# A change to a kernel

A Trainium2 kernel in raw Bass. Each change is traced through the code before it is run; then its result is given, and at the end why.

## The inputs

From the reference program:

~~~python
D_MODEL = 1024
BATCH = 1
SEQ = 128
DEPTH = 2
DEC_BATCH = 1
DEC_SEQ = 512
PAST_LEN = 256
GRID_W = 64
HEAD_DIM = 64
RET_HEADS = 4
RWKV_HEADS = 8
MLSTM_HEADS = 4
RET_W = RET_HEADS * HEAD_DIM
RWKV_W = RWKV_HEADS * HEAD_DIM
MLSTM_W = MLSTM_HEADS * HEAD_DIM
MIX_W = RET_W + RWKV_W + MLSTM_W
RWKV_DECAY_RANK = 64
RWKV_A_RANK = 64
RWKV_GATE_RANK = 128
MLSTM_GATES = 2 * 2 * MLSTM_HEADS
RET_IN = 4 * RET_W
RWKV_IN = 3 * RWKV_W + RWKV_DECAY_RANK + RWKV_A_RANK + RWKV_GATE_RANK
MLSTM_IN = 4 * MLSTM_W + MLSTM_GATES
IN_COLS = RET_IN + RWKV_IN + MLSTM_IN
CHUNK = 128
ROPE_BASE = 10000.0
PEER_HEADS = 8
PEER_NKEYS = 128
PEER_EXPERTS = PEER_NKEYS * PEER_NKEYS
PEER_QDIM = 256
PEER_HALF = PEER_QDIM // 2
PEER_TOPK = 16
PEER_BLOCK = 128
DEEPNORM_ALPHA = (2 * DEPTH) ** 0.25
DEEPNORM_BETA = (8 * DEPTH) ** -0.25
LN_EPS = 1e-5
kernel_name = 'hybrid_ret_rwkv7_mlstm_peer_dit_step'
~~~

The reference program's inputs, by name, type and shape:

~~~text
x_prompt: float32 [1, 128, 1024]
x_sample: float32 [1, 512, 1024]
c: float32 [1, 1024]
state_ret: float32 [1, 2, 2, 4, 64, 64]
state_rwkv: float32 [1, 2, 2, 8, 64, 64]
state_mlstm_c: float32 [1, 2, 2, 4, 64, 64]
state_mlstm_n: float32 [1, 2, 2, 4, 64]
state_mlstm_m: float32 [1, 2, 2, 4]
c_ctx: float32 [1024]
w_mod: float32 [2, 1024, 6144]
b_mod: float32 [2, 6144]
w_in: float32 [2, 1024, 3856]
w_out: float32 [2, 1024, 1024]
ret_decay: float32 [2, 2, 4]
ret_gn: float32 [2, 2, 256]
rwkv_mu: float32 [2, 1792]
rwkv_w0: float32 [2, 2, 512]
rwkv_w_up: float32 [2, 2, 64, 512]
rwkv_a0: float32 [2, 2, 512]
rwkv_a_up: float32 [2, 2, 64, 512]
rwkv_g_up: float32 [2, 128, 512]
rwkv_kk: float32 [2, 512]
rwkv_ka: float32 [2, 512]
rwkv_rk: float32 [2, 512]
rwkv_gn: float32 [2, 2, 512]
mlstm_conv: float32 [2, 3, 512]
mlstm_gate_bias: float32 [2, 2, 2, 4]
mlstm_gn: float32 [2, 2, 256]
ln1: float32 [2, 2, 1024]
ln2: float32 [2, 2, 1024]
peer_wq: float32 [2, 1024, 2048]
peer_keys: float32 [2, 8, 2, 128, 128]
peer_u: float32 [2, 16384, 1024]
peer_v: float32 [2, 16384, 1024]
~~~

## The kernel

This version passes the check below. Parts that the changes do not touch are left out, as marked.

~~~python
from contextlib import ExitStack
import concourse.bass as bass
from concourse import mybir
P = 128
D_MODEL = 1024
KC = D_MODEL // P
NT = 5
TOK = NT * P
LAT = TOK - P
HT = TOK // 2
DEPTH = 2
HD = 64
# ... lines 13 to 31 left out
AX = mybir.AxisListType.X
ds = bass.ds
# ... lines 34 to 38 left out
    def inc(self, ins):
        self.n += 1
        ins.then_inc(self.sem, 1)
    def sync(self):
        self.eng.wait_ge(self.sem, self.n)
# ... lines 44 to 56 left out
    def sb(self, name, shape, dt=F32):
        return tile(self.nc, self.ctx, name, shape, dt)
# ... lines 59 to 62 left out
def bc(ap, axis, n):
    v = ap.unsqueeze(axis)
    shape = list(v.shape)
    shape[axis] = n
    return v.to_broadcast(shape)
# ... lines 68 to 82 left out
def build(nc, D):
    with ExitStack() as ctx:
        def sb(name, shape, dt=F32):
            return tile(nc, ctx, name, shape, dt)
        PS = ctx.enter_context(nc.psum_tensor("PS", [P, 8, 512], F32))
        ident = sb("ident", [P, P])
        ones = sb("ones", [P, P])
# ... lines 90 to 92 left out
        X = D["x_work"]
        load_all(nc, [(ident[:], D["c_ident"]), (ones[:], D["c_ones"]), (selc[:], D["c_selc"]), (X, D["x"])])
        with nc.Fori(0, DEPTH) as layer:
            modulation(nc, D, layer, modT, grow, PS, ident)
            with ExitStack() as mixer:
                def mb(name, shape, dt=F32):
                    return tile(nc, mixer, name, shape, dt)
                B = {"chan": mb("chan", [P, CT, COLS]),
# ... lines 101 to 128 left out
        S = ph.sem
# ... lines 130 to 188 left out
        S = ph.sem
# ... lines 190 to 237 left out
def project_in(nc, D, layer, hh, hl, B, PS):
    chan, tokm, prm = B["chan"], B["tokm"], B["prm"]
    NCH, TW = 8, TM // 8
    with Phase(nc, "prm_loaded pads_zero wa_loaded wb_loaded ta_loaded tb_loaded hi_ready split acc_ready acc_read tacc_ready tacc_read") as ph:
        S = ph.sem
# ... lines 243 to 248 left out
        with nc.Block() as block:
            @block.sync
            def _(sp):
                with sp.Fori(0, CT // 2) as i:
                    for b in range(2):
                        sp.wait_ge(S("split"), i * 2 + b + 1)
                        sp.dma_start(wt[:, b], of_layer(of_layer(D["w_ch"], layer), i * 2 + b)).then_inc(S(WL[b]), 16)
                w_tm = of_layer(D["w_tm"], layer)
                for i in range(NCH):
                    if i >= 2:
                        sp.wait_ge(S("split"), CT + 1 + i)
# ... lines 260 to 263 left out
            def _(act):
                act.sem_inc(S("acc_ready"), 2)
                with act.Fori(0, CT // 2) as i:
                    for b in range(2):
                        act.wait_ge(S(WL[b]), i * 16 + 16)
                        act.wait_ge(S("acc_ready"), i * 2 + b + 1)
                        act.activation(wth[:, b], wt[:, b], ACT.Copy).then_inc(S("hi_ready"), 1)
                for i in range(NCH):
# ... lines 272 to 274 left out
                    act.activation(wkh[:, i % 2], wk[:, i % 2], ACT.Copy).then_inc(S("hi_ready"), 1)
            @block.gpsimd
            def _(pool):
                pool.sem_inc(S("split"), 2)
                for c in (0, 1 + P, COLS - 1):
                    pool.memset(chan[:, :, c:c + 1], 0.0).then_inc(S("pads_zero"), 1)
                with pool.Fori(0, CT // 2) as i:
                    for b in range(2):
                        pool.wait_ge(S("hi_ready"), i * 2 + b + 1)
                        pool.tensor_tensor(wtl[:, b], wt[:, b], wth[:, b].bitcast(F32), ALU.subtract).then_inc(S("split"), 1)
                for i in range(NCH):
                    pool.wait_ge(S("hi_ready"), CT + i + 1)
                    pool.tensor_tensor(wkl[:, i % 2], wk[:, i % 2], wkh[:, i % 2].bitcast(F32), ALU.subtract).then_inc(S("split"), 1)
                pool.wait_ge(S("pads_zero"), 3)
            @block.tensor
            def _(pe):
                with pe.Fori(0, CT // 2) as i:
                    for b in range(2):
                        pe.wait_ge(S("split"), i * 2 + b + 3)
# ... lines 294 to 302 left out
                for i in range(NCH):
                    pe.wait_ge(S("split"), CT + i + 3)
# ... lines 305 to 315 left out
            def _(dve):
# ... lines 317 to 324 left out
                for o in range(NCH * NT):
                    i, t = o // NT, o % NT
                    dve.wait_ge(S("tacc_ready"), o + 1)
                    dve.tensor_copy(tokm[:, t, i * TW:(i + 1) * TW], PS[:, 4 + o % 4, 0:TW]).then_inc(S("tacc_read"), 1)
# ... lines 329 to 331 left out
def prepare(nc, D, layer, B, PS):
    chan, tokm, prm, kkn, gates = B["chan"], B["tokm"], B["prm"], B["kkn"], B["gates"]
    with Phase(nc, "c_loaded shifted conv_ready silu_done low_done key_ready square_ready sums_ready root_ready z_ready ln_ready dve_step act_step") as ph:
        S = ph.sem
# ... lines 336 to 348 left out
        with nc.Block() as block:
# ... lines 350 to 354 left out
            def _(dve):
# ... lines 356 to 359 left out
                dve.tensor_tensor(rw[:, :, 1:IN + 1], rw[:, :, 1:IN + 1], tmp[:], ALU.add).then_inc(S("shifted"), 1)
                dve.wait_ge(S("shifted"), 1)
                dve.tensor_tensor(kkn[:], rw[:, 4:8, 1:IN + 1], bc(prm[:, 22:26], 2, IN), ALU.mult).then_inc(S("key_ready"), 1)
# ... lines 363 to 367 left out
                dve.tensor_tensor(t0, t0, t1, ALU.add).then_inc(S("conv_ready"), 1)
                dve.wait_ge(S("c_loaded"), 16 * len(loads))
                dve.tensor_tensor(gates[:], tokm[:, :, GATES:TM], bc(gbias[:], 1, NT), ALU.add).then_inc(S("z_ready"), 1)
                qk = tokm[:, 1:NT, 0:512].rearrange("p t (h z i) -> p t h z i", h=8, z=2)
                x1, x2 = qk[:, :, :, 0, :], qk[:, :, :, 1, :]
                cb, sbb = bc(cos[:], 2, 8), bc(sin[:], 2, 8)
# ... lines 374 to 425 left out
def rwkv(nc, D, layer, B, PS, ident, ones):
    with ExitStack() as ctx:
        W = {n: tile(nc, ctx, "r_" + n, s) for n, s in {
            "tri": [P, 2, 257],
            "strict": [P, 2, P], "near": [P, 2, P],
            "incl": [P, 2, P], "strictT": [P, 2, P],
            "lvl": [P, 4, P],
            "lora": [P, 2, 512],
# ... lines 434 to 443 left out
        with Phase(nc, "zeroed") as ph:
            with nc.Block() as block:
                @block.gpsimd
                def _(pool):
                    pool.memset(W["state"][:], 0.0).then_inc(ph.sem("zeroed"), 1)
                    pool.memset(B["Y"][:], 0.0).then_inc(ph.sem("zeroed"), 1)
                    pool.wait_ge(ph.sem("zeroed"), 2)
# ... lines 451 to 456 left out
def rwkv_tiles(nc, B, W, PS, ident, ones, tiles):
    chan, prm, kkn, Y, state = B["chan"], B["prm"], B["kkn"], B["Y"], W["state"]
# ... lines 459 to 462 left out
    with Phase(nc, "dve_step " + " ".join(f"{n}{d}" for n in names.split() for d in range(2))) as ph:
        def S(name, d):
            return ph.sem(f"{name}{d}")
# ... lines 466 to 471 left out
        with nc.Block() as block:
            @block.scalar
            def _(act):
                for d in range(2):
                    c0 = tile_cols(tiles[d])
                    act.activation(W["low"][d][:], chan[:, 12, ds(c0, P)], ACT.Copy).then_inc(S("cur_ready", d), 1)
                    act.activation(W["v"][d][:], chan[:, 8:12, ds(c0, P)], ACT.Copy).then_inc(S("cur_ready", d), 1)
                for d in range(2):
# ... lines 480 to 486 left out
                    act.activation(W["vt"][d][:], PS[:, 4 * d + 2, :], ACT.Copy).then_inc(S("vt_ready", d), 1)
# ... lines 488 to 493 left out
                for d in range(2):
                    act.wait_ge(S("tok_turned", d), 1)
                    act.activation(W["btk"][d][:], PS[:, 4 * d + 2, :], ACT.Copy).then_inc(S("tok_ready", d), 1)
                    act.activation(W["ktk"][d][:], PS[:, 4 * d + 1, :], ACT.Copy).then_inc(S("tok_ready", d), 1)
                for half in range(2):
                    for k in range(3):
                        for d in range(2):
                            act.wait_ge(S("pow_ready", d), 3 * half + k + 1)
                            if k < 2:
                                act.activation(W["E"][d][:], four(d, 0), ACT.Copy).then_inc(S("pow_act", d), 1)
                            act.activation(W["ET"][d][:], four(d, 1), ACT.Copy).then_inc(S("pow_act", d), 1)
                    for k in range(3):
                        for d in range(2):
                            act.wait_ge(S("merge_ready", d), 6 * half + 2 * k + 1)
                            act.activation(W["T"][d][:], four(d, 0, HD), ACT.Copy).then_inc(S("merge_act", d), 1)
                            act.wait_ge(S("zt_turned", d), 3 * half + k + 1)
                            act.activation(W["ZT"][d][:], four(d, 1), ACT.Copy).then_inc(S("zt_ready", d), 1)
# ... lines 511 to 514 left out
                    for d in range(2):
                        act.wait_ge(S("sa_ready", d), half + 1)
                        act.activation(W["L"][d][:, 2:4, :].rearrange("p j n -> p (j n)"), PS[:, 4 * d + 2, 0:4 * HD], ACT.Copy).then_inc(S("sas_ready", d), 1)
            @block.vector
            def _(dve):
                ch = Chain(dve, ph.sem("dve_step"))
                for d in range(2):
                    c0 = tile_cols(tiles[d])
# ... lines 523 to 537 left out
                    dve.tensor_tensor(W["s0"][d][:], state[:, d], bc(W["eM"][d][:], 2, HD), ALU.mult).then_inc(S("feat_ready", d), 1)
                for half in range(2):
                    for d in range(2):
                        E, G = W["E"][d], W["G"][d]
                        for h, j, q, s in HEADS:
# ... lines 543 to 546 left out
                            dve.tensor_tensor(G[:, h, 1:3, :], g[:, :, 1, :], bc(W["incl"][:, d, :], 1, 2), ALU.mult).then_inc(S("g_read", d), 1)
                    for d in range(2):
# ... lines 549 to 553 left out
                        dve.tensor_tensor(W["Z"][d][:], bc(ident[:], 1, 4), E[:], ALU.subtract).then_inc(S("inv_start", d), 1)
                        ch.sync()
                        dve.tensor_tensor(ET[:], L[:], bc(W["lvl"][:, 0, :], 1, 4), ALU.mult).then_inc(S("inv_start", d), 1)
                    for k in range(1, 4):
                        for d in range(2):
# ... lines 559 to 564 left out
                            dve.tensor_tensor(Z[:], Z[:], four(d, 2), ALU.add).then_inc(S("pow_dve", d), 1)
# ... lines 566 to 575 left out
                    for d in range(2):
# ... lines 577 to 586 left out
                        dve.tensor_tensor(state[:, d, js, :], state[:, d, js, :], bc(W["ePC"][d][:, js], 2, HD), ALU.mult).then_inc(S("half_done", d), 1)
# ... lines 588 to 590 left out
            def _(pool):
                for half in range(2):
                    for k, out in enumerate(("E", "ET", "E")):
                        for d in range(2):
                            last = (S("pow_ready", d), 3 * half + 3), (S("zp_ready", d), 3 * half + 3), (S("merge_ready", d), 6 * half + 1)
                            pool.wait_ge(*last[k])
                            pool.tensor_tensor(W[out][d][:], W["L"][d][:], bc(W["lvl"][:, k + 1, :], 1, 4), ALU.mult).then_inc(S("lm_ready", d), 1)
            @block.tensor
            def _(pe):
                for d in range(2):
# ... lines 601 to 603 left out
                    pe.matmul(PS[:, b, :], ones[0:1, :], W["w0"][0:1, d, :], start=False, stop=True).then_inc(S("z_ready", d), 1)
# ... lines 605 to 620 left out
                for d in range(2):
# ... lines 622 to 624 left out
                    for c in range(4):
                        pe.transpose(PS[:, b + 2, c * P:(c + 1) * P], W["bt"][d][:, c, :], ident[:])
                        mm = pe.transpose(PS[:, b + 1, c * P:(c + 1) * P], W["kt"][d][:, c, :], ident[:])
                    mm.then_inc(S("tok_turned", d), 1)
                for half in range(2):
# ... lines 630 to 646 left out
                    for k in range(4):
                        for d in range(2):
# ... lines 649 to 659 left out
                            if k < 3:
                                for s in range(4):
                                    o = slice(s * P, s * P + P)
# ... lines 663 to 666 left out
                    for k in range(3):
                        for d in range(2):
# ... lines 669 to 678 left out
                            for s in range(4):
                                mm = pe.transpose(PS[:, 4 * d + 1, s * P:s * P + P], Z[:, s, :], ident[:])
# ... lines 681 to 687 left out
                    for d in range(2):
                        KR, G, s0, vt = (W[n][d] for n in ("KR", "G", "s0", "vt"))
                        for h, j, q, s in HEADS:
                            o, J = slice(j * HD, (j + 1) * HD), 2 * half + j
# ... lines 692 to 701 left out
                    for d in range(2):
                        KR, G, s0, vt, L = (W[n][d] for n in ("KR", "G", "s0", "vt", "L"))
                        pe.wait_ge(S("sas_ready", d), half + 1)
                        for h, j, q, s in HEADS:
                            o, J, vc = slice(j * HD, (j + 1) * HD), 2 * half + j, slice((4 * half + h) * HD, (4 * half + h + 1) * HD)
                            sa = L[:, 2 + j, (h % 2) * HD:(h % 2 + 1) * HD]
                            pe.matmul(PS[:, 4 * d + h % 2, o], KR[q, J, 1, :], s0[q, J, :], start=True, stop=False)
                            pe.matmul(PS[:, 4 * d + h % 2, o], G[:, h, 1, :], sa, start=False, stop=False)
                            mm = pe.matmul(PS[:, 4 * d + h % 2, o], G[:, h, 2, :], vt[:, vc], start=False, stop=True)
                        mm.then_inc(S("y_ready", d), 1)
                        for j in range(2):
                            o, c = slice(j * P, (j + 1) * P), slice((2 * half + j) * P, (2 * half + j + 1) * P)
                            pe.matmul(PS[:, 4 * d + 3, o], W["btk"][d][:, c], L[:, 2 + j, :], start=True, stop=False)
                            mm = pe.matmul(PS[:, 4 * d + 3, o], W["ktk"][d][:, c], vt[:, c], start=False, stop=True)
                        mm.then_inc(S("y_ready", d), 1)
        ph.meet()
def row_bc(ap, layer):
    v = ap[ds(layer, 1)].partition_broadcast(P)
    names = " ".join("bcdefg"[:len(v.shape) - 2])
    return v.rearrange(f"p a {names} -> p (a {names.split()[0]}) {' '.join(names.split()[1:])}")
def linear(nc, D, layer, B, PS, ident, ones):
    with ExitStack() as ctx:
        def sb(name, shape, dt=F32):
            return tile(nc, ctx, name, shape, dt)
        W = {n: sb("l_" + n, s) for n, s in {
# ... lines 727 to 737 stand in the diff
            S = ph.sem
            with nc.Block() as block:
                @block.gpsimd
# ... lines 741 to 748 stand in the diff
                    act.wait_ge(S("dist_ready"), 1)
                    act.activation(W["wret"][:], W["wret"][:], ACT.Exp).then_inc(S("w_ready"), 1)
                    act.activation(W["fret"][:], W["fret"][:], ACT.Exp).then_inc(S("w_ready"), 1)
                    act.wait_ge(S("w_ready"), 2)
                @block.vector
                def _(dve):
                    ch = Chain(dve, S("dve_step"))
                    dve.wait_ge(S("lg_ready"), 1)
                    ch(dve.tensor_scalar(W["rdec"][:], W["rdec"][:], -1.0, None, ALU.mult))
                    for d in range(2):
                        for h in range(4):
                            lg = W["rdec"][:, 4 * d + h:4 * d + h + 1]
                            ch.inc(dve.scalar_tensor_tensor(W["wret"][:, d, h, :], W["dist"][:, d, :], lg, W["negm"][:, d, :], ALU.mult, ALU.add))
                            ch.inc(dve.tensor_scalar(W["fret"][:, d, :, h], W["pos"][:, d, :], lg, None, ALU.mult))
                    ch.sync()
                    dve.engine_nop().then_inc(S("dist_ready"), 1)
            ph.meet()
        linear_tiles(nc, B, W, PS, ident, ones, (0, 0))
        load_all(nc, [(of_layer(D["o_la"], layer), W["state"][:]), (D["o_m"][ds(layer, 1), :], W["m"][0:1].rearrange("p d h -> p (d h)"))])
        load_all(nc, [(W["state"][:], of_layer(D["s_la"], layer)), (W["m"][:].rearrange("p d h -> p (d h)"), row_bc(D["s_m"], layer))])
        with nc.Fori(0, NT - 1) as j:
# ... lines 770 to 823 stand in the diff
                    ch.inc(dve.tensor_tensor(Dm[:], Dm[:], bc(g[:], 2, P), ALU.subtract))
                    ch.inc(dve.tensor_tensor(sm[:, 0, :], m[:, d, :], g[:], ALU.subtract))
                    ch.inc(dve.scalar_tensor_tensor(sm[:, 1, :], b[:, 0:4], -1.0, g[:], ALU.mult, ALU.subtract))
                    ch.inc(dve.tensor_tensor(sm[:, 2, :], c[:], gl[:], ALU.subtract))
# ... lines 828 to 904 stand in the diff
    SEMS = ("x_loaded w_loaded rk_step rk_ready sil_ready og_ready gb_made gbs_ready heads_ready centred squared hvar_ready hroot_ready "
            "mix_ready turned T_ready out_ready out_read var_ready root_ready norm_ready gain_done row_ready stored dve_step")
    with Phase(nc, SEMS) as ph:
        S = ph.sem
        W = {n: ph.sb("m_" + n, s) for n, s in {
            "wo": [P, KC, D_MODEL], "gup": [P, 512], "gn": [P, 2, D_MODEL], "ln": [P, 2, D_MODEL], "hsel": [P, 2],
            "gb": [P, 2, D_MODEL], "x": [P, D_MODEL], "y": [P, 2, D_MODEL], "sq": [P, D_MODEL], "T": [P, KC, P],
            "rk": [P, 4, P], "sil": [P, 256], "og": [P, 256], "bon": [P, 8],
            "mean": [P, 16], "var": [P, 2, 16], "st": [P, 2, 6], "mv": [P, 2, 4]}.items()}
        loads = [(W["gup"][:], of_layer(D["g_up"], layer)), (W["gn"][:], row_bc(D["gn"], layer)), (W["ln"][:], row_bc(D["ln1"], layer)),
                 (W["hsel"][:], D["c_hsel"]), (W["wo"][:], of_layer(D["w_out"], layer).rearrange("(k p) n -> p k n", p=P))]
        x, sq = W["x"], W["sq"]
        with nc.Block() as block:
            @block.sync
            def _(sp):
                for dst, src in loads:
                    sp.dma_start(dst, src).then_inc(S("w_loaded"), 16)
                for t in range(NT):
                    if t:
# ... lines 924 to 932 left out
            def _(pool):
                def bonus_products(t):
                    c = slice(tile_cols(t), tile_cols(t) + P)
# ... lines 936 to 939 left out
                    pool.tensor_tensor(W["rk"][:], W["rk"][:], bc(prm[:, 30:34], 2, P), ALU.mult).then_inc(S("rk_ready"), 1)
                bonus_products(0)
                for t in range(NT):
# ... lines 943 to 948 left out
                    pool.tensor_tensor(y, y, W["ln"][:, 1, :], ALU.add).then_inc(S("row_ready"), 1)
            @block.scalar
            def _(act):
                def gates(t):
                    if t:
                        act.wait_ge(S("mix_ready"), t)
                    act.activation(W["sil"][:], tokm[:, t, 768:1024], ACT.Silu).then_inc(S("sil_ready"), 1)
                    act.activation(W["og"][:], tokm[:, t, ML_O:ML_O + 256], ACT.Sigmoid).then_inc(S("og_ready"), 1)
                def first(t):
# ... lines 958 to 962 left out
                    act.activation(W["T"][:], PS[:, 6:8, :].rearrange("p b (k n) -> p (b k) n", n=P), ACT.Copy).then_inc(S("T_ready"), 1)
# ... lines 964 to 966 left out
                for cond in range(2):
                    act.wait_ge(S("gb_made"), cond + 1)
                    act.activation(W["gb"][:, cond, :], PS[:, 4 + 2 * cond:6 + 2 * cond, :].rearrange("p b n -> p (b n)"), ACT.Copy).then_inc(S("gbs_ready"), 1)
                gates(0)
                first(0)
                for t in range(1, NT):
                    gates(t)
                    first(t)
# ... lines 975 to 977 left out
            def _(pe):
                def heads(t):
                    c = tile_cols(t)
                    if t:
                        pe.wait_ge(S("mix_ready"), t)
                    pe.matmul(PS[:, 1, :], chan[:, 13, c:c + P], W["gup"][:], start=True, stop=True)
                    for k in range(4):
                        pe.transpose(PS[:, 2, k * P:(k + 1) * P], chan[:, 8 + k, c:c + P], ident[:])
                    pe.wait_ge(S("rk_ready"), t + 1)
                    for k in range(4):
                        mm = pe.matmul(PS[:, 3, 2 * k:2 * k + 2], W["rk"][:, k, :], W["hsel"][:], start=True, stop=True)
                    mm.then_inc(S("heads_ready"), 1)
                def turn(t):
                    pe.wait_ge(S("mix_ready"), t + 1)
                    for k in range(KC):
                        mm = pe.transpose(PS[:, 6 + k // 4, (k % 4) * P:(k % 4 + 1) * P], W["y"][:, t % 2, k * P:(k + 1) * P], ident[:])
                    mm.then_inc(S("turned"), 1)
                def project(t):
# ... lines 996 to 1001 left out
                    mm.then_inc(S("out_ready"), 1)
# ... lines 1003 to 1007 left out
                heads(0)
                pe.wait_ge(S("gbs_ready"), 2)
                for t in range(NT):
                    turn(t)
                    if t + 1 < NT:
                        heads(t + 1)
                    project(t)
            @block.vector
            def _(dve):
                ch = Chain(dve, S("dve_step"))
                var, mean = W["var"], W["mean"]
                def first(t):
# ... lines 1020 to 1026 left out
                    dve.tensor_tensor(y3, yt, bc(mean[:], 2, HD), ALU.subtract).then_inc(S("centred"), 1)
                    dve.wait_ge(S("squared"), t + 1)
                    ch(dve.tensor_reduce(var[:, 0, :], s3, AX, ALU.add))
                    dve.tensor_scalar(var[:, 0, :], var[:, 0, :], 1.0 / HD, EPS, ALU.mult, ALU.add).then_inc(S("hvar_ready"), 1)
# ... lines 1031 to 1044 left out
                def second(t):
                    y, mv = W["y"][:, t % 2, :], W["mv"][:, t % 2]
                    dve.wait_ge(S("out_ready"), t + 1)
# ... lines 1048 to 1061 left out
def norm_rows(dve, S, ch, y, st, mv, t):
# ... lines 1063 to 1066 left out
    dve.tensor_scalar(mv[:, 2:3], mv[:, 1:2], EPS, None, ALU.add).then_inc(S("var_ready"), 1)
# ... lines 1068 to 1072 left out
        def sb(name, shape, dt=F32):
            return tile(nc, ctx, name, shape, dt)
# ... lines 1075 to 1087 left out
def queries(nc, D, layer, hh, hl, scores, iota, PS):
    with Phase(nc, "k_loaded wa_loaded wb_loaded hi_ready split acc_ready q_ready s_ready s_read") as ph:
        S = ph.sem
# ... lines 1091 to 1093 left out
        qT = ph.sb("pqT", [P, 2, TOK])
        WL = ["wa_loaded", "wb_loaded"]
        with nc.Block() as block:
            @block.sync
            def _(sp):
                sp.dma_start(keys[:], of_layer(D["keys"], layer)).then_inc(S("k_loaded"), 16)
                sp.dma_start(iota[:], D["c_iota"]).then_inc(S("k_loaded"), 16)
                with sp.Fori(0, 8) as i:
                    for b in range(2):
                        sp.wait_ge(S("split"), i * 2 + b + 1)
                        sp.dma_start(wt[:, b], of_layer(of_layer(D["wq"], layer), i * 2 + b)).then_inc(S(WL[b]), 16)
            @block.tensor
            def _(pe):
# ... lines 1107 to 1109 left out
                def queries_of(i, b):
                    pe.wait_ge(S("split"), i * 2 + b + 3)
# ... lines 1112 to 1137 left out
            def _(pool):
                pool.sem_inc(S("split"), 2)
                with pool.Fori(0, 8) as i:
                    for b in range(2):
                        pool.wait_ge(S("hi_ready"), i * 2 + b + 1)
                        pool.tensor_tensor(wl[:, b], wt[:, b], wh[:, b].bitcast(F32), ALU.subtract).then_inc(S("split"), 1)
            @block.scalar
            def _(act):
                with act.Fori(0, 8) as i:
                    for b in range(2):
                        act.wait_ge(S(WL[b]), i * 16 + 16)
                        act.wait_ge(S("acc_ready"), i * 2 + b + 1)
                        act.activation(wh[:, b], wt[:, b], ACT.Copy).then_inc(S("hi_ready"), 1)
            @block.vector
            def _(dve):
                dve.sem_inc(S("q_ready"), 4)
                dve.sem_inc(S("s_read"), 4)
                def evacuate(i, b):
                    dve.wait_ge(S("acc_ready"), i * 2 + b + 3)
                    dve.wait_ge(S("s_ready"), i * 2 + b + 1)
                    for z in range(2):
                        dve.tensor_copy(qT[:, b, z * HT:(z + 1) * HT], PS[:, 2 * b + z, 0:HT]).then_inc(S("q_ready"), 1)
# ... lines 1160 to 1175 left out
def top_tile(nc, ph, K, scores, slots, iota, PS, ident, t):
    S = ph.sem
    NEG = -3.0e38
    with nc.Block() as block:
        @block.scalar
        def _(act):
            act.activation(K["s"][:], scores[:, ds(t, 1), :, :].rearrange("p a g n -> p (a g) n"), ACT.Copy).then_inc(S("cur_ready"), 1)
# ... lines 1183 to 1185 left out
            act.activation(slots[:, :, ds(t * P, P)], PS[:, 0, 0:3 * P].rearrange("p (a n) -> p a n", a=3), ACT.Copy).then_inc(S("done"), 1)
            act.wait_ge(S("done"), 1)
        @block.vector
        def _(dve):
# ... lines 1190 to 1215 left out
            dve.tensor_tensor(K["tv"][:], K["tv"][:], bc(K["sum"][:], 2, TOPK), ALU.subtract).then_inc(S("e_ready"), 1)
# ... lines 1217 to 1227 left out
            dve.tensor_tensor(K["sl"][:, 2, :].rearrange("p (h k) -> p h k", h=8), K["tv"][:], bc(K["sum"][:], 2, TOPK), ALU.mult).then_inc(S("slots_ready"), 1)
# ... lines 1229 to 1235 left out
def spread(nc, D, slots, iota, PS):
    OCT = 8
# ... lines 1238 to 1240 left out
    with Phase(nc, "cur_ready eq_ready a_ready b_ready w_ready w_read s0_stored s1_stored") as ph:
        S = ph.sem
# ... lines 1243 to 1245 left out
        with nc.Block() as block:
            @block.scalar
            def _(act):
                for b in range(2):
                    act.sem_inc(S(f"s{b}_stored"), 16)
                with act.Fori(0, NBATCH // 2) as i:
                    for b in range(2):
                        act.activation(cur[:, b], slots[:, :, ds(i * 2 * NB + b * NB, NB)], ACT.Copy).then_inc(S("cur_ready"), 1)
                        act.wait_ge(S(f"s{b}_stored"), i * 16 + 16)
                        for q in range(QB):
                            act.wait_ge(S("w_ready"), i * 2 * QB + b * QB + q + 2 * SLOTS + 1)
                            act.activation(Wt[:, b, :, 4 * q:4 * q + 4], PS[:, q % 8, :].rearrange("p (t e) -> p e t", t=4), ACT.Copy).then_inc(S("w_read"), 1)
            @block.vector
            def _(dve):
                dve.sem_inc(S("w_ready"), 2 * SLOTS)
                with dve.Fori(0, NBATCH // 2) as i:
                    for b in range(2):
                        dve.wait_ge(S("cur_ready"), i * 2 + b + 1)
                        for n in range(SETS):
# ... lines 1265 to 1267 left out
                            dve.tensor_tensor(A[:, s], bc(cur[:, b, 0, rows], 2, P), bc(iota[:], 1, OCT), ALU.is_equal).then_inc(S("eq_ready"), 1)
                            dve.tensor_tensor(Bh[:, s], bc(cur[:, b, 1, rows], 2, P), bc(iota[:], 1, OCT), ALU.is_equal).then_inc(S("b_ready"), 1)
            @block.gpsimd
            def _(pool):
                with pool.Fori(0, NBATCH // 2) as i:
                    for b in range(2):
                        for n in range(SETS):
                            s = (b * SETS + n) % SLOTS
                            pool.wait_ge(S("eq_ready"), i * 2 * SETS + b * SETS + n + 1)
                            pool.tensor_tensor(A[:, s], A[:, s], bc(cur[:, b, 2, n * OCT:(n + 1) * OCT], 2, P), ALU.mult).then_inc(S("a_ready"), 1)
            @block.tensor
            def _(pe):
                pe.sem_inc(S("w_read"), 8)
                with pe.Fori(0, NBATCH // 2) as i:
                    for b in range(2):
                        for n in range(SETS):
                            s = (b * SETS + n) % SLOTS
                            pe.wait_ge(S("a_ready"), i * 2 * SETS + b * SETS + n + 1)
                            pe.wait_ge(S("b_ready"), i * 2 * SETS + b * SETS + n + 1)
                            for q in range(OCT // 4):
                                bank = (n * OCT // 4 + q) % 8
# ... lines 1289 to 1301 left out
def split_rows(nc, src, hi, lo, PS):
    with Phase(nc, "hi_ready lo_ready") as ph:
        with nc.Block() as block:
            @block.scalar
            def _(act):
                for k in range(KC):
                    act.activation(hi[:, k, :], src[:, k, :], ACT.Copy).then_inc(ph.sem("hi_ready"), 1)
# ... lines 1309 to 1315 left out
def experts(nc, D, layer, hh, hl, ffn, PS):
    SEMS = ("u0_loaded u1_loaded v0_loaded v1_loaded g_loaded uhi_ready u_split vhi_ready v_split h_ready gelu_ready "
            "wf_ready whi_ready w_split o_ready o_read")
    with Phase(nc, SEMS) as ph:
        S = ph.sem
# ... lines 1321 to 1329 left out
        with nc.Block() as block:
            @block.sync
            def _(sp):
                with sp.Fori(0, NGRP) as i:
                    for e in range(GRP):
# ... lines 1335 to 1337 left out
                        sp.dma_start(v[:, e % 2, :], pv[:, ds(i * GRP + e, 1), :].rearrange("p a n -> p (a n)")).then_inc(S(f"v{e % 2}_loaded"), 16)
                        if e == 0:
                            sp.wait_ge(S("wf_ready"), i * GRP + 2)
                            sp.dma_start(g[:], wts[:, :, ds(i * GRP, GRP), :].rearrange("n p e t -> p n e t")).then_inc(S("g_loaded"), 16)
            @block.tensor
            def _(pe):
# ... lines 1344 to 1354 left out
                def outputs(i):
                    pe.wait_ge(S("w_split"), i * GRP + GRP + 2)
                    pe.wait_ge(S("v_split"), i * GRP + GRP + 2)
                    for o in range(OT):
# ... lines 1359 to 1365 left out
                        mm.then_inc(S("o_ready"), 1)
# ... lines 1367 to 1406 left out
                pool.sem_inc(S("o_ready"), 1)
# ... lines 1408 to 1450 left out
        S = ph.sem
        W = {n: ph.sb("f_" + n, s) for n, s in {"x": [P, NT, D_MODEL], "ln": [P, 2, D_MODEL], "st": [P, 2, 6], "mv": [P, NT, 4],
                                                 "gb": [P, 2, D_MODEL]}.items()}
# ... lines 1454 to 1506 left out
    inc = [(s <= t).astype(float), (s >= t).astype(float)]
# ... lines 1508 to 1526 left out
def layouts(np, I):
# ... lines 1528 to 1536 left out
    ch = np.concatenate([w[..., 1024:2816], w[..., 2816:3328]], -1).reshape(L, KC, P, CT, P)
# ... lines 1538 to 1547 left out
    ret, mc, mn = I["state_ret"][0], I["state_mlstm_c"][0], I["state_mlstm_n"][0]
# ... lines 1549 to 1563 left out
def kernel(**inputs):
# ... lines 1565 to 1567 left out
    I = {n: np.asarray(a) for n, a in inputs.items()}
# ... lines 1569 to 1581 left out
~~~

## The check

Each version is built for the chip and then run in the instruction-level simulator with its race detector on. The run must end, and the outputs must be finite and agree with the reference within bounds. A version can fail by a data race, a semaphore race, a deadlock, NaN or inf, wrong values, a read of memory that it has not written, or a refusal by the build. The simulator fills memory that was never written with NaN and refuses most reads of bytes that still belong to an earlier tile.

## Change 1, to the kernel above

~~~diff
--- before.py
+++ after.py
@@ -727,11 +727,13 @@
             "cum": [P, 2, P], "negm": [P, 2, P], "dist": [P, 2, P], "pos": [P, 2, 3],
             "rdec": [P, 8], "wret": [P, 2, 4, P], "fret": [P, 2, 3, 4],
             "state": [P, 2, 4, HD + 1],
-            "m": [P, 2, 4],
+            "m": [P, 2, 4]}.items()}
+        for n, s in {
             "qk": [P, 512], "qT": [P, 4, P], "kT": [P, 4, P], "va": [P, 8, HD + 1], "gc": [P, 16],
             "b": [P, 8], "c": [P, 4], "diag": [P, 4, P], "Dm": [P, 4, P], "gl": [P, 4], "g": [P, 4], "mn": [P, 4],
             "sm": [P, 4, 4], "f": [P, 3, 8], "cs": [P, 4], "SC": [P, 8, P], "SCT": [P, 8, P], "ku": [P, 8, HD],
-            "num": [P, 8, HD + 1], "den": [P, 4]}.items()}
+            "num": [P, 8, HD + 1], "den": [P, 4]}.items():
+            W[n] = [sb(f"l_{n}{d}", s) for d in range(2)]
         load_all(nc, [(W["cum"][:], D["c_cum"]), (W["negm"][:], D["c_negm"]), (W["dist"][:], D["c_dist"]),
                       (W["pos"][:], D["c_pos"]), (W["rdec"][:], row_bc(D["ret_decay"], layer))])
         with Phase(nc, "zeroed lg_ready dist_ready w_ready dve_step") as ph:
@@ -741,8 +743,9 @@
                 def _(pool):
                     pool.memset(W["state"][:], 0.0).then_inc(S("zeroed"), 1)
                     pool.memset(W["m"][:], 0.0).then_inc(S("zeroed"), 1)
-                    pool.memset(W["va"][:], 1.0).then_inc(S("zeroed"), 1)
-                    pool.wait_ge(S("zeroed"), 3)
+                    for d in range(2):
+                        pool.memset(W["va"][d][:], 1.0).then_inc(S("zeroed"), 1)
+                    pool.wait_ge(S("zeroed"), 4)
                 @block.scalar
                 def _(act):
                     act.activation(W["rdec"][:], W["rdec"][:], ACT.Exp).then_inc(S("lg_ready"), 1)
@@ -770,54 +773,62 @@
             linear_tiles(nc, B, W, PS, ident, ones, (j + 1, 4 - j))
 def linear_tiles(nc, B, W, PS, ident, ones, tiles):
     chan, tokm, gates, Y = B["chan"], B["tokm"], B["gates"], B["Y"]
-    state, m, qk, qT, kT, va, gc, b, c, diag, Dm = (W[n] for n in "state m qk qT kT va gc b c diag Dm".split())
-    gl, g, mn, sm, f, cs, SC, SCT, ku, num, den = (W[n] for n in "gl g mn sm f cs SC SCT ku num den".split())
+    state, m = W["state"], W["m"]
+    KV = 4 * (HD + 1)
+    def work(names, d):
+        return [W[n][d] for n in names.split()]
     def by_parity(ap):
         return ap.rearrange("p (j x) n -> p x j n", x=2)
-    def halves(b, n):
-        return PS[:, b:b + 2, 0:4 * n].rearrange("p x (j n) -> p x j n", n=n)
-    def heads(bank, n, k=4):
-        return PS[:, bank, 0:k * n].rearrange("p (h n) -> p h n", n=n)
+    def halves(d, b, n):
+        return PS[:, 4 * d + b:4 * d + b + 2, 0:4 * n].rearrange("p x (j n) -> p x j n", n=n)
+    def heads(d, b, n, first=0):
+        return PS[:, 4 * d + b, first:first + 4 * n].rearrange("p (h n) -> p h n", n=n)
     with Phase(nc, "cur_ready v_ready qk_turned qk_ready b_ready diag_ready cb_ready logs_ready w_ready s_ready sc_ready "
-                   "sct_turned sct_ready o_ready u_ready chunk_done dve_step") as ph:
+                   "sct_turned sct_ready o_ready u_ready dve_step") as ph:
         S = ph.sem
         with nc.Block() as block:
             @block.gpsimd
             def _(pool):
                 for d in range(2):
-                    if d:
-                        pool.wait_ge(S("chunk_done"), d)
                     for i, c0 in enumerate((512, ML_V)):
-                        pool.tensor_copy(va[:, 4 * i:4 * i + 4, 0:HD], tokm[:, ds(tiles[d], 1), c0:c0 + 256].rearrange("p a (h n) -> p (a h) n", h=4)).then_inc(S("v_ready"), 1)
+                        pool.tensor_copy(W["va"][d][:, 4 * i:4 * i + 4, 0:HD], tokm[:, ds(tiles[d], 1), c0:c0 + 256].rearrange("p a (h n) -> p (a h) n", h=4)).then_inc(S("v_ready"), 1)
             @block.scalar
             def _(act):
                 for d in range(2):
                     t, c0 = tiles[d], tile_cols(tiles[d])
-                    if d:
-                        act.wait_ge(S("chunk_done"), d)
+                    qk, gc, qT, kT = work("qk gc qT kT", d)
                     act.activation(qk[:], tokm[:, ds(t, 1), 0:512].rearrange("p a n -> p (a n)"), ACT.Copy).then_inc(S("cur_ready"), 1)
                     act.activation(gc[:], gates[:, ds(t, 1), :].rearrange("p a n -> p (a n)"), ACT.Copy).then_inc(S("cur_ready"), 1)
                     act.activation(qT[:, 2:4, :], chan[:, 14:16, ds(c0, P)], ACT.Copy).then_inc(S("cur_ready"), 1)
                     act.activation(kT[:, 2:4, :], chan[:, 16:18, ds(c0, P)], ACT.Copy).then_inc(S("cur_ready"), 1)
+                for d in range(2):
+                    qT, kT = work("qT kT", d)
                     act.wait_ge(S("qk_turned"), d + 1)
-                    act.activation(qT[:, 0:2, :], heads(4, P)[:, 0:2, :], ACT.Copy).then_inc(S("qk_ready"), 1)
-                    act.activation(kT[:, 0:2, :], heads(4, P)[:, 2:4, :], ACT.Copy).then_inc(S("qk_ready"), 1)
+                    act.activation(qT[:, 0:2, :], heads(d, 2, P)[:, 0:2, :], ACT.Copy).then_inc(S("qk_ready"), 1)
+                    act.activation(kT[:, 0:2, :], heads(d, 2, P)[:, 2:4, :], ACT.Copy).then_inc(S("qk_ready"), 1)
+                for d in range(2):
+                    Dm, sm = work("Dm sm", d)
                     act.wait_ge(S("logs_ready"), d + 1)
                     act.activation(Dm[:], Dm[:], ACT.Exp).then_inc(S("w_ready"), 1)
                     act.activation(sm[:], sm[:], ACT.Exp).then_inc(S("w_ready"), 1)
+                for d in range(2):
                     act.wait_ge(S("sct_turned"), d + 1)
-                    act.activation(SCT[:], PS[:, 4:6, :].rearrange("p b (h n) -> p (b h) n", n=P), ACT.Copy).then_inc(S("sct_ready"), 1)
+                    act.activation(W["SCT"][d][:], PS[:, 4 * d:4 * d + 2, :].rearrange("p b (h n) -> p (b h) n", n=P), ACT.Copy).then_inc(S("sct_ready"), 1)
             @block.vector
             def _(dve):
                 ch = Chain(dve, S("dve_step"))
                 for d in range(2):
+                    b, c, gc, diag = work("b c gc diag", d)
                     dve.wait_ge(S("b_ready"), d + 1)
-                    ch(dve.tensor_copy(b[:], PS[:, 0, 0:8]))
+                    ch(dve.tensor_copy(b[:], PS[:, 4 * d, 0:8]))
                     ch(dve.tensor_tensor(c[:], gc[:, 8 * d:8 * d + 4], b[:, 0:4], ALU.subtract))
                     dve.tensor_tensor(diag[:], bc(ident[:], 1, 4), bc(c[:], 2, P), ALU.mult).then_inc(S("diag_ready"), 1)
+                for d in range(2):
+                    b, c, gl, g, mn, Dm, sm = work("b c gl g mn Dm sm", d)
+                    cb = heads(d, 1, P)
                     dve.wait_ge(S("cb_ready"), d + 1)
-                    ch.inc(dve.tensor_reduce(gl[:], heads(1, P), AX, ALU.max))
-                    ch(dve.tensor_tensor(Dm[:], heads(1, P), bc(W["negm"][:, d, :], 1, 4), ALU.add))
+                    ch.inc(dve.tensor_reduce(gl[:], cb, AX, ALU.max))
+                    ch(dve.tensor_tensor(Dm[:], cb, bc(W["negm"][:, d, :], 1, 4), ALU.add))
                     ch(dve.tensor_reduce(g[:], Dm[:], AX, ALU.max))
                     ch.inc(dve.tensor_tensor(g[:], g[:], m[:, d, :], ALU.max))
                     ch(dve.tensor_tensor(gl[:], gl[:], m[:, d, :], ALU.max))
@@ -828,77 +839,83 @@
                     ch.inc(dve.tensor_tensor(sm[:, 3, :], m[:, d, :], gl[:], ALU.subtract))
                     ch(dve.tensor_tensor(mn[:], b[:, 4:8], gl[:], ALU.add))
                     dve.tensor_copy(m[:, d, :], mn[:]).then_inc(S("logs_ready"), 1)
+                for d in range(2):
+                    f, sm, ku, qk, cs, SC, Dm = work("f sm ku qk cs SC Dm", d)
                     dve.wait_ge(S("w_ready"), 2 * d + 2)
                     ch.inc(dve.tensor_copy(f[:, :, 0:4], W["fret"][:, d]))
                     ch.inc(dve.tensor_copy(f[:, 0, 4:8], sm[:, 0, :]))
                     ch(dve.tensor_copy(f[:, 1:3, 4:8], sm[:, 2:4, :]))
                     ch.inc(dve.tensor_tensor(ku[:, 0:4, :], qk[:, 256:512].rearrange("p (h n) -> p h n", h=4), bc(f[:, 1, 0:4], 2, HD), ALU.mult))
-                    ch.inc(dve.tensor_tensor(ku[:, 4:8, :], heads(5, HD), bc(f[:, 1, 4:8], 2, HD), ALU.mult))
+                    ch.inc(dve.tensor_tensor(ku[:, 4:8, :], heads(d, 0, HD, 256), bc(f[:, 1, 4:8], 2, HD), ALU.mult))
                     for x in range(2):
                         q = slice(64 * x, 64 * x + 64)
                         ch.inc(dve.tensor_copy(cs[q, :], f[q, 2, x:8:2]))
                     dve.wait_ge(S("s_ready"), d + 1)
-                    ch.inc(dve.tensor_tensor(by_parity(SC[:, 0:4, :]), halves(2, P)[:, :, 0:2, :], by_parity(W["wret"][:, d]), ALU.mult))
-                    ch(dve.tensor_tensor(by_parity(SC[:, 4:8, :]), halves(2, P)[:, :, 2:4, :], by_parity(Dm[:]), ALU.mult))
+                    ch.inc(dve.tensor_tensor(by_parity(SC[:, 0:4, :]), halves(d, 2, P)[:, :, 0:2, :], by_parity(W["wret"][:, d]), ALU.mult))
+                    ch.inc(dve.tensor_tensor(by_parity(SC[:, 4:8, :]), halves(d, 2, P)[:, :, 2:4, :], by_parity(Dm[:]), ALU.mult))
+                    ch.sync()
                     dve.engine_nop().then_inc(S("sc_ready"), 1)
+                for d in range(2):
+                    f, num, den, sm, cs = work("f num den sm cs", d)
                     dve.wait_ge(S("o_ready"), d + 1)
                     ws = bc(f[:, 0, :].rearrange("p (j x) -> p x j", x=2), 3, HD + 1)
-                    ch(dve.tensor_tensor(by_parity(num[:]), halves(0, HD + 1), ws, ALU.mult))
-                    ch(dve.tensor_tensor(by_parity(num[:]), by_parity(num[:]), halves(6, HD + 1), ALU.add))
+                    ch(dve.tensor_tensor(by_parity(num[:]), halves(d, 2, HD + 1), ws, ALU.mult))
+                    ch(dve.tensor_tensor(by_parity(num[:]), by_parity(num[:]), halves(d, 0, HD + 1), ALU.add))
                     ch(dve.scalar_tensor_tensor(den[:], num[:, 4:8, HD], -1.0, num[:, 4:8, HD], ALU.mult, ALU.max))
                     ch(dve.tensor_tensor(den[:], den[:], sm[:, 1, :], ALU.max))
                     ch(dve.reciprocal(den[:], den[:]))
-                    ch(dve.tensor_tensor(num[:, 4:8, 0:HD], num[:, 4:8, 0:HD], bc(den[:], 2, HD), ALU.mult))
+                    ch.inc(dve.tensor_tensor(num[:, 4:8, 0:HD], num[:, 4:8, 0:HD], bc(den[:], 2, HD), ALU.mult))
+                    dve.wait_ge(S("u_ready"), d + 1)
+                    ch(dve.tensor_tensor(state[:, d], state[:, d], bc(cs[:], 2, HD + 1), ALU.mult))
+                    for x in range(2):
+                        q = slice(64 * x, 64 * x + 64)
+                        o = KV + (HD + 1) * x
+                        ch.inc(dve.tensor_tensor(state[q, d], state[q, d], PS[q, 4 * d:4 * d + 4, o:o + HD + 1], ALU.add))
                     for i, o in enumerate((0, 768)):
                         yt = Y[:, ds(tiles[d], 1), o:o + 256].rearrange("p a (h n) -> p (a h) n", h=4)
                         ch.inc(dve.tensor_tensor(yt, yt, num[:, 4 * i:4 * i + 4, 0:HD], ALU.add))
-                    dve.wait_ge(S("u_ready"), d + 1)
-                    ch(dve.tensor_tensor(state[:, d], state[:, d], bc(cs[:], 2, HD + 1), ALU.mult))
-                    for j in range(4):
-                        for x in range(2):
-                            q = slice(64 * x, 64 * x + 64)
-                            o = (j % 3) * 130 + 65 * x
-                            ch.inc(dve.tensor_tensor(state[q, d, j, :], state[q, d, j, :], PS[q, 2 + j // 3, o:o + 65], ALU.add))
                     ch.sync()
-                    dve.engine_nop().then_inc(S("chunk_done"), 1)
-                    dve.wait_ge(S("chunk_done"), d + 1)
             @block.tensor
             def _(pe):
                 for d in range(2):
+                    gc, qk, kT = work("gc qk kT", d)
                     pe.wait_ge(S("cur_ready"), 4 * d + 4)
-                    pe.matmul(PS[:, 0, 0:4], W["cum"][:, d, :], gc[:, 8 * d + 4:8 * d + 8], start=True, stop=True)
-                    pe.matmul(PS[:, 0, 4:8], ones[:], gc[:, 8 * d + 4:8 * d + 8], start=True, stop=True).then_inc(S("b_ready"), 1)
+                    pe.matmul(PS[:, 4 * d, 0:4], W["cum"][:, d, :], gc[:, 8 * d + 4:8 * d + 8], start=True, stop=True)
+                    pe.matmul(PS[:, 4 * d, 4:8], ones[:], gc[:, 8 * d + 4:8 * d + 8], start=True, stop=True).then_inc(S("b_ready"), 1)
                     for i in range(4):
-                        pe.transpose(PS[:, 4, i * P:(i + 1) * P], qk[:, i * P:(i + 1) * P], ident[:])
+                        pe.transpose(PS[:, 4 * d + 2, i * P:(i + 1) * P], qk[:, i * P:(i + 1) * P], ident[:])
                     for i in range(2):
-                        mm = pe.transpose(PS[:, 5, i * P:(i + 1) * P], kT[:, 2 + i, :], ident[:])
+                        mm = pe.transpose(PS[:, 4 * d, 256 + i * P:256 + (i + 1) * P], kT[:, 2 + i, :], ident[:])
                     mm.then_inc(S("qk_turned"), 1)
+                for d in range(2):
+                    qT, kT = work("qT kT", d)
                     pe.wait_ge(S("diag_ready"), d + 1)
-                    pe.matmul(PS[:, 1, :], ones[:], diag[:].rearrange("p h n -> p (h n)"), start=True, stop=True).then_inc(S("cb_ready"), 1)
+                    pe.matmul(PS[:, 4 * d + 1, :], ones[:], W["diag"][d][:].rearrange("p h n -> p (h n)"), start=True, stop=True).then_inc(S("cb_ready"), 1)
                     pe.wait_ge(S("qk_ready"), 2 * d + 2)
                     for h in range(8):
                         j, q = h // 2, slice(64 * (h % 2), 64 * (h % 2) + 64)
-                        mm = pe.matmul(PS[:, 2 + h % 2, j * P:(j + 1) * P], qT[q, j, :], kT[q, j, :], start=True, stop=True)
+                        mm = pe.matmul(PS[:, 4 * d + 2 + h % 2, j * P:(j + 1) * P], qT[q, j, :], kT[q, j, :], start=True, stop=True)
                     mm.then_inc(S("s_ready"), 1)
+                for d in range(2):
                     pe.wait_ge(S("sc_ready"), d + 1)
                     for h in range(8):
-                        mm = pe.transpose(PS[:, 4 + h // 4, (h % 4) * P:(h % 4 + 1) * P], SC[:, h, :], ident[:])
+                        mm = pe.transpose(PS[:, 4 * d + h // 4, (h % 4) * P:(h % 4 + 1) * P], W["SC"][d][:, h, :], ident[:])
                     mm.then_inc(S("sct_turned"), 1)
                     for h in range(8):
-                        j, q, o = h // 2, slice(64 * (h % 2), 64 * (h % 2) + 64), (h // 2) * 65
-                        pe.matmul(PS[:, h % 2, o:o + 65], qT[q, j, :], state[q, d, j, :], start=True, stop=True)
+                        j, q, o = h // 2, slice(64 * (h % 2), 64 * (h % 2) + 64), (h // 2) * (HD + 1)
+                        pe.matmul(PS[:, 4 * d + 2 + h % 2, o:o + HD + 1], W["qT"][d][q, j, :], state[q, d, j, :], start=True, stop=True)
+                for d in range(2):
+                    SCT, va, ku = work("SCT va ku", d)
                     pe.wait_ge(S("sct_ready"), d + 1)
                     pe.wait_ge(S("v_ready"), 2 * d + 2)
                     for h in range(8):
-                        o = (h // 2) * 65
-                        mm = pe.matmul(PS[:, 6 + h % 2, o:o + 65], SCT[:, h, :], va[:, h, :], start=True, stop=True)
+                        o = (h // 2) * (HD + 1)
+                        mm = pe.matmul(PS[:, 4 * d + h % 2, o:o + HD + 1], SCT[:, h, :], va[:, h, :], start=True, stop=True)
                     mm.then_inc(S("o_ready"), 1)
                     for j in range(4):
-                        o = (j % 3) * 130
-                        mm = pe.matmul(PS[:, 2 + j // 3, o:o + 130], ku[:, 2 * j:2 * j + 2, :].rearrange("p h n -> p (h n)"),
+                        mm = pe.matmul(PS[:, 4 * d + j, KV:KV + 2 * (HD + 1)], ku[:, 2 * j:2 * j + 2, :].rearrange("p h n -> p (h n)"),
                                        va[:, 2 * j:2 * j + 2, :].rearrange("p h n -> p (h n)"), start=True, stop=True)
                     mm.then_inc(S("u_ready"), 1)
-                    pe.wait_ge(S("chunk_done"), d + 1)
         ph.meet()
 def mix_out(nc, D, layer, B, X, grow, selc, PS, ident):
     chan, tokm, prm, Y = B["chan"], B["tokm"], B["prm"], B["Y"]
~~~

### Trace

1. The diff, in order.
- `W`: constants, `state` and `m` stay single; `qk` to `den` become lists of two tiles.
- Setup: two `va` memsets, `zeroed` target 4.
- `linear_tiles` helpers: `halves(d, b, n)` and `heads(d, b, n, first)` address banks 4d+b; `KV` = 260; `chunk_done` goes.
- Pool and ACT: per-direction tiles, loops split by stage.
- DVE: b, diag, logs, SC and output loops split; state update reads four banks in one operand; new order around `u_ready`.
- PE: everything in banks 4d..4d+3; the kT transposes move to bank 4d columns 256:512, u to bank 4d+j columns 260:390.

2. Do the names bind? The first comprehension closes after `"m"`; the `for` fills the other names with `sb(f"l_{n}{d}", s)`. Every per-direction name is fetched by `work` or `W[n][d]`, while `state`, `m`, `cum`, `negm`, `wret`, `fret` are read undivided. `l_va0` and `l_va1` are both memset to 1.0, so column 64 of each head is written before PE reads `va`. Increments: 1 + 1 + 2 = 4, matching the wait.

3. Space: the second copies add about 6 KiB for qk, qT, kT, 8 KiB for SC and SCT, 4 KiB for diag and Dm, about 6 KiB for va, ku, num, and little else: near 24.5 KiB per partition. The mixer sizes are in omitted lines, so no total is formed.

4. Semaphore counts. `cur_ready`: ACT gives four for d=0, then four for d=1; PE waits 4 and 8. `qk_ready`: two per direction, waits 2 and 4. `w_ready`: waits 2 and 4. `v_ready`: waits 2 and 4. `diag_ready`, `cb_ready`, `logs_ready`, `s_ready`, `sc_ready`, `sct_turned`, `o_ready`, `u_ready`: one per direction, waits d+1. Each has one producing engine.
Can they cycle? PE turns both directions; DVE makes both diags; PE makes cb and scores; DVE makes logs; ACT exponentiates; DVE makes SC; PE transposes; ACT copies; PE makes o and u. Every wait points to an earlier stage, so no deadlock.

5. Does removing `chunk_done` free a buffer early? It guarded reuse of single tiles by d=1. Each direction now has its own tiles and four banks; `state[:, d]` and `m[:, d, :]` are disjoint slices. The phase's last DVE line is `ch.sync()`, covering the `ch.inc` additions to state and Y. Within a direction, DVE writes `state` only after `u_ready`, which follows PE's state reads in issue order; the Trainium skill's TensorE page says matmuls start and complete in program order. That guard is replaced.

6. SBUF dependencies on DVE. The `f` writes are synced by the third `ch(...)` before `ku` and `cs` read it. `ku` and SC are synced before `engine_nop` raises `sc_ready`. `num`'s final multiply is `ch.inc`; the next `ch` on `state` waits for the cumulative count, so Y's additions read finished `num`. `cs` was covered earlier. These close.

7. Shapes of the u read: `PS[q, 4 * d:4 * d + 4, o:o + HD + 1]` is 64 x 4 x 65. For x=0, columns 260:325 hold even heads; for x=1, 325:390 hold odd heads. PE writes `KV:KV + 130` in bank 4d+j, two heads each 65 wide. Values and partitions agree with `state[q, d]`. The o columns reach (7//2)*65 + 65 = 260, so bytes of o and u do not overlap.

8. PSUM banks, d=0, first trip. PE writes columns 0:8 of bank 0 and raises `b_ready` on the second small matmul. It continues without a wait: four transposes into bank 2, then `pe.transpose(PS[:, 4 * d, 256 + i * P:256 + (i + 1) * P], kT[:, 2 + i, :], ident[:])` into bank 0. DVE, released by the same `b_ready`, runs `ch(dve.tensor_copy(b[:], PS[:, 4 * d, 0:8]))` from bank 0. Does anything put the copy before those transposes? PE's next wait is `diag_ready`, after the turns of both directions. Nothing orders them. The bytes differ, but the bank and all four quadrants are the same. The skill's PSUM page states that a TensorE write and a VectorE read in one bank and quadrant collide even at disjoint columns, and that the hardware does not arbitrate. In the old lines kT went to bank 5 and b stayed in bank 0.

9. Is the gap wide enough to make this harmless? Four transposes stand between the release and the first bank 0 write, so a fast copy may finish first. Time is not an order, though; the pair is unordered for d=1 in bank 4 too.

10. Other bank handovers. ACT reads bank 4d+2 for qT, kT; the scores write it after `qk_ready`: closed. DVE reads `cb` in bank 4d+1 and `ku`'s source in bank 4d; the SCT transposes write both after `sc_ready`: closed. The state products overwrite 4d+2 and 4d+3 after the same wait, while ACT reads 4d and 4d+1: separate banks. The o matmuls wait on `sct_ready`: closed. Even and odd heads use different row halves and go to different banks.

11. The output stage. PE raises `o_ready` on the last o matmul, then issues four u matmuls to banks 4d, 4d+1, 4d+2, 4d+3, each N=130, with no wait. DVE waits `o_ready` and starts `halves(d, 2, HD + 1)`, reading banks 4d+2 and 4d+3, then `halves(d, 0, HD + 1)`, reading 4d and 4d+1. DVE waits `u_ready` only after the `num`/`den` chain. So for d=0 a DVE read of banks 2 and 3 meets PE's write of banks 2 and 3, released at the same moment; no gap stands here beyond the first two short matmuls. In the old lines o lay in banks 0, 1, 6, 7 and u in 2, 3, which kept them apart. For d=1 the same holds in banks 6 and 7.

12. Do written-bits matter? Each u matmul has `start=True`, clearing the bits of its whole bank, o columns included, but the data stays and every group is a single matmul. No accumulation follows, so the values would hold.

13. Weighing: arithmetic, counts, shapes and SBUF order close. Two same-bank PE/DVE pairs are left unordered, the one after `o_ready` overlapping almost surely, the one after `b_ready` met earlier if flagged by order. The forecast is a PSUM bank conflict reported as a race. The remaining doubt is whether the detector compares banks or only bytes, since no bytes overlap.

Verdict before the run: it fails with a data race (chance of passing: 30 in 100).

### Result

The version failed with a data race.

~~~text
PsumBankConflict: PSUM bank conflict (core 0): DVE READ(PS) and the earlier PE WRITE(PS) both use PSUM bank 0, partitions 0-31, and nothing orders them: the earlier instruction is PE instruction #4468 and engine DVE is only synchronized with PE instructions through #4462.
Prior Instruction I-5127 :  PE Matmult out=[dt.float32@PS_set+384:[[4096, 128], [1, 128]]] in=[dt.float32@ident_49_set:[[128, 128], [1, 128]], dt.float32@l_kT0_4809_set+384:[[512, 128], [1, 128]]] start_tensor_calc=True stop_tensor_calc=True is_transpose=True tile_size=(128, 128) tile_position=(0, 0)  update:S[qk_turned_4954]++1
Current Instruction I-5004 : DVE TensorCopy wait:S[b_ready_4956]>=1 out=[dt.float32@l_b0_4815_set:[[8, 128], [1, 8]]] in=[dt.float32@PS_set:[[4096, 128], [1, 8]]]  update:S[dve_step_4967]++1
~~~

## Trying a fix

Step 8 found it: DVE I-5004 reads `b` in bank 0 columns 0:8, while PE I-5127, #4468, writes kT at +384 and DVE is synchronized through #4462. Move `b` to bank 4d+3. Step 11's pair needs `u_ready` before DVE's first `num` read.

~~~diff
--- before.py
+++ after.py
@@ -821,5 +821,5 @@
                     b, c, gc, diag = work("b c gc diag", d)
                     dve.wait_ge(S("b_ready"), d + 1)
-                    ch(dve.tensor_copy(b[:], PS[:, 4 * d, 0:8]))
+                    ch(dve.tensor_copy(b[:], PS[:, 4 * d + 3, 0:8]))
                     ch(dve.tensor_tensor(c[:], gc[:, 8 * d:8 * d + 4], b[:, 0:4], ALU.subtract))
                     dve.tensor_tensor(diag[:], bc(ident[:], 1, 4), bc(c[:], 2, P), ALU.mult).then_inc(S("diag_ready"), 1)
@@ -859,4 +859,5 @@
                     f, num, den, sm, cs = work("f num den sm cs", d)
                     dve.wait_ge(S("o_ready"), d + 1)
+                    dve.wait_ge(S("u_ready"), d + 1)
                     ws = bc(f[:, 0, :].rearrange("p (j x) -> p x j", x=2), 3, HD + 1)
                     ch(dve.tensor_tensor(by_parity(num[:]), halves(d, 2, HD + 1), ws, ALU.mult))
@@ -866,5 +867,4 @@
                     ch(dve.reciprocal(den[:], den[:]))
                     ch.inc(dve.tensor_tensor(num[:, 4:8, 0:HD], num[:, 4:8, 0:HD], bc(den[:], 2, HD), ALU.mult))
-                    dve.wait_ge(S("u_ready"), d + 1)
                     ch(dve.tensor_tensor(state[:, d], state[:, d], bc(cs[:], 2, HD + 1), ALU.mult))
                     for x in range(2):
@@ -881,6 +881,6 @@
                     gc, qk, kT = work("gc qk kT", d)
                     pe.wait_ge(S("cur_ready"), 4 * d + 4)
-                    pe.matmul(PS[:, 4 * d, 0:4], W["cum"][:, d, :], gc[:, 8 * d + 4:8 * d + 8], start=True, stop=True)
-                    pe.matmul(PS[:, 4 * d, 4:8], ones[:], gc[:, 8 * d + 4:8 * d + 8], start=True, stop=True).then_inc(S("b_ready"), 1)
+                    pe.matmul(PS[:, 4 * d + 3, 0:4], W["cum"][:, d, :], gc[:, 8 * d + 4:8 * d + 8], start=True, stop=True)
+                    pe.matmul(PS[:, 4 * d + 3, 4:8], ones[:], gc[:, 8 * d + 4:8 * d + 8], start=True, stop=True).then_inc(S("b_ready"), 1)
                     for i in range(4):
                         pe.transpose(PS[:, 4 * d + 2, i * P:(i + 1) * P], qk[:, i * P:(i + 1) * P], ident[:])
~~~

Bank 4d+3 is next written by the scores, after `diag_ready`, which follows the `b` copy; ACT meanwhile reads only 4d+2. With `u_ready` waited first, DVE reads o and u after the direction's last PE write. PE needs no DVE signal between `o_ready` and `u_ready`, so no cycle arises. Counts and space stay unchanged. The remaining risk is a hidden fault in left-out lines or in the four-bank state read, which outweighs the risk from the moved wait. Chance of passing: 90 in 100.

The patched version passed the check.

The run shows that the move of `b` and the earlier `u_ready` wait together pass the check; the version was not run on a chip. The patch cures the reported fault and keeps the two-direction layout. All four banks that DVE reads are also written by the u matmuls, so the earlier `u_ready` wait gives up only an overlap that was itself unordered. It leaves the `o_ready` wait redundant. No run tested either part alone, and step 11's pair was never reported.

## Why change 1 failed

The rule comes from the message and from the Trainium skill's PSUM page: two engines need an order per bank and quadrant, even on disjoint columns. Before change 1, kT went to bank 5 and b to bank 0, so the missing wait after `b_ready` did no harm.

On a chip, the PSUM page measured PE-write with VectorE-read collisions as status 1004 with mostly wrong data for the reader. The harm needs the two accesses to overlap in time; whether they do in this kernel was not run.

The trace in hindsight. Step 8 decided it, with the pair that the message names. It has one false detail: "PE's next wait is `diag_ready`, after the turns of both directions". After the d=0 turns the next wait is `pe.wait_ge(S("cur_ready"), 4 * d + 4)`, value 8 for d=1. It comes after the bank 0 transposes and counts ACT's copies, so the finding stands.

The result settles step 13's doubt: the checker compares banks, not only bytes.

Step 11's second pair, u matmuls writing banks that DVE reads after `o_ready`, was not reached by the failing run. The patched version orders it, because DVE waits for `u_ready` before its first output read. Step 13's "overlapping almost surely" was a guess.

To carry over. When PSUM banks are repacked, check for each semaphore that releases one engine's access whether another engine can touch that same bank and quadrant, at any columns, before a wait that depends on the access being done.
